# A change to a kernel

A Trainium2 kernel in raw Bass. Each change is traced through the code before it is run; then its result is given, and at the end why.

## The inputs

From the reference program:

~~~python
D_MODEL = 1024
BATCH = 1
SEQ = 256
DEPTH = 2
CHUNK = 64
N_EVEN = (DEPTH + 1) // 2
N_ODD = DEPTH // 2
EPS = 1e-6
NEG_INF = -1e30
HEAD_DIM = 64
A_HEADS = 8
A_KV_HEADS = 2
A_GROUP = A_HEADS // A_KV_HEADS
A_WINDOW = 128
A_WIN_CHUNKS = A_WINDOW // CHUNK
B_HEADS = 8
B_LEFT_CHUNKS = 8
B_MAX_REL = 256
A_Q_W = A_HEADS * HEAD_DIM
A_KV_W = A_KV_HEADS * HEAD_DIM
B_W = B_HEADS * HEAD_DIM
IN_W = A_Q_W + 2 * A_KV_W + 3 * B_W
IN_SPLITS = [A_Q_W, A_Q_W + A_KV_W, A_Q_W + 2 * A_KV_W, A_Q_W + 2 * A_KV_W + B_W, A_Q_W + 2 * A_KV_W + 2 * B_W]
MIX_W = A_Q_W + B_W
C_HEADS = 16
C_Q_LORA = 384
C_KV_LORA = 256
C_NOPE = 64
C_ROPE = 32
C_QK = C_NOPE + C_ROPE
C_V = 64
ROPE_THETA = 10000.0
Q_BLOCK = 128
D_FF = 2816
N_EXPERTS = 8
TOP_K = 2
EXPERT_FF = 3584
kernel_name = "hybrid_chunk_causal_swa_u2_mla_moe"
~~~

The reference program's inputs, by name, type and shape:

~~~text
x: float32 [1, 256, 1024]
ev_attn_norm: float32 [1, 1024]
ev_w_in: float32 [1, 1024, 2304]
ev_a_q_norm: float32 [1, 64]
ev_a_k_norm: float32 [1, 64]
ev_a_sinks: float32 [1, 8]
ev_b_q_norm: float32 [1, 64]
ev_b_k_norm: float32 [1, 64]
ev_b_rel_bias: float32 [1, 8, 513]
ev_w_out: float32 [1, 1024, 1024]
ev_ffn_norm: float32 [1, 1024]
ev_w_gate: float32 [1, 1024, 2816]
ev_w_up: float32 [1, 1024, 2816]
ev_w_down: float32 [1, 2816, 1024]
od_attn_norm: float32 [1, 1024]
od_w_dq: float32 [1, 1024, 384]
od_q_a_norm: float32 [1, 384]
od_w_uq: float32 [1, 384, 1536]
od_w_dkv: float32 [1, 1024, 288]
od_kv_a_norm: float32 [1, 256]
od_w_ukv: float32 [1, 256, 2048]
od_q_norm: float32 [1, 96]
od_k_norm: float32 [1, 96]
od_w_o: float32 [1, 1024, 1024]
od_ffn_norm: float32 [1, 1024]
od_router: float32 [1, 1024, 8]
od_e_gate: float32 [1, 8, 1024, 3584]
od_e_up: float32 [1, 8, 1024, 3584]
od_e_down: float32 [1, 8, 3584, 1024]
~~~

## The kernel

This version passes the check below. Parts that the changes do not touch are left out, as marked.

~~~python
from contextlib import ExitStack
import numpy as np
import concourse.bass as bass
from concourse import mybir
ALU = mybir.AluOpType
ACT = mybir.ActivationFunctionType
AX = mybir.AxisListType
F32 = mybir.dt.float32
F32R = mybir.dt.float32r
I32 = mybir.dt.int32
U32 = mybir.dt.uint32
P = 128
D = 1024
KD = D // P
SEQ = 256
TB = SEQ // P
CHUNK = 64
EPS = 1e-6
NEG = -1e30
HD = 64
A_HEADS, A_KV, B_HEADS = 8, 2, 8
IN_W = 2304
MAX_REL = 256
C_HEADS, C_NOPE, C_ROPE, C_V = 16, 64, 32, 64
C_QK = C_NOPE + C_ROPE
Q_LORA, KV_LORA = 384, 256
D_FF = 2816
N_EXP = 8
E_FF = 3584
CAP = 128
OVER = 3
SLOTS = N_EXP + OVER
NW = 512
RING = 7
PIECE = KD * NW
SPLITS = 4
QUARTER = PIECE // 4
LEAD = SPLITS
E_PLACES = 7 * (0, 1, 2, 3, 4) + (0, 1, 2, 3) + 9 * (0, 1, 2, 3, 4)
AHEAD = 4
HEADS0 = A_HEADS + B_HEADS
HEADS = HEADS0 + C_HEADS
KBUFS = 4
LANES = 128 + 256
CHUNKS = (2, 2, 2, 1)
A_Q, A_K, A_V, B_Q, B_K, B_V = 0, 512, 640, 768, 1280, 1792
C_ID, C_TRI, C_IOTA, C_DIST, C_MASK, C_ROT = 0, 128, 256, 384, 768, 1152
C_TOK = C_ROT + TB * 2 * C_ROPE
C_ALL = C_TOK + TB
G_FWD = {0: 0, 1: KD, 2: 2 * KD, 3: 3 * KD}
G_QA = 4 * KD
G_KVA = G_QA + Q_LORA // P
G_AQ = G_KVA + KV_LORA // P
G_AK, G_BQ, G_BK, G_CQ, G_CK = (G_AQ + i for i in range(1, 6))
G_ALL = G_CK + 1
def gain_rows(inputs):
    g = np.ones((G_ALL, P), np.float32)
    for n, name in enumerate(("ev_attn_norm", "ev_ffn_norm", "od_attn_norm", "od_ffn_norm")):
        g[G_FWD[n]:G_FWD[n] + KD] = inputs[name].reshape(KD, P)
    g[G_QA:G_KVA] = inputs["od_q_a_norm"].reshape(-1, P)
    g[G_KVA:G_AQ] = inputs["od_kv_a_norm"].reshape(-1, P)
    for row, name in ((G_AQ, "ev_a_q_norm"), (G_AK, "ev_a_k_norm"), (G_BQ, "ev_b_q_norm"), (G_BK, "ev_b_k_norm")):
        g[row, 0:HD] = inputs[name][0]
    for row, name in ((G_CQ, "od_q_norm"), (G_CK, "od_k_norm")):
        g[row, 0:C_NOPE] = inputs[name][0, 0:C_NOPE]
    return g
# ... lines 67 to 86 left out
def plan(w):
    pieces, quarters = [], []
    def add(stage, src, nk, n, place, kind="", c=0):
        per = 2 if n <= NW else 1
        first = len(quarters)
        for k in range(0, nk, per):
            quarters.append((len(pieces), k, min(per, nk - k)))
        pieces.append(dict(stage=stage, src=src, nk=nk, n=n, place=place, kind=kind, c=c, per=per,
                           q0=first, q1=len(quarters)))
    def cols(ap, c0, n):
        return ap[0, :, c0:c0 + n].rearrange("(k p) n -> p k n", p=P)
# ... lines 98 to 103 left out
    down = lambda c: w["w_down"][0, chunks[c][0]:sum(chunks[c]), :].rearrange("(k p) n -> p k n", p=P)
    for c, (c0, n) in enumerate(chunks):
        for kind, name in (("gate", "w_gate"), ("up", "w_up")):
# ... lines 107 to 115 left out
    for j, (stage, src, nk, n) in enumerate(small):
# ... lines 117 to 120 left out
def expert_order():
    order = []
    last = len(CHUNKS) - 1
    for c, parts in enumerate(CHUNKS):
        order += [("gate", c, p) for p in range(parts)] + [("up", c, p) for p in range(parts)]
        for d in [c - 1] * (c > 0) + [c] * (c == last):
            order += [("down", d, p) for p in range(CHUNKS[d])]
    return order
def place_of(q):
    return E_PLACES[q % len(E_PLACES)]
def same_place_before(q):
    return max(r for r in range(q - len(E_PLACES), q) if place_of(r) == place_of(q))
def trunk(nc, a, out):
    x_in, const = a["x"], a["const"]
    weights = {"w_in": a["ev_w_in"], "w_out": a["ev_w_out"], "w_gate": a["ev_w_gate"], "w_up": a["ev_w_up"],
               "w_down": a["ev_w_down"], "w_dq": a["od_w_dq"], "w_uq": a["od_w_uq"], "w_dkv": a["od_w_dkv"],
               "w_ukv": a["od_w_ukv"], "w_o": a["od_w_o"]}
    pieces, quarters = plan(weights)
    NQ = len(quarters)
    order = expert_order()
    EQ = 4 * len(order)
    NCH = len(CHUNKS)
    uses = [0] * RING
    for p in pieces:
        p["turn"] = uses[p["place"]]
        uses[p["place"]] += 1
    stage_pieces = lambda s: [n for n, p in enumerate(pieces) if p["stage"] == s]
    with ExitStack() as ctx:
        def sb(name, shape, dt=F32):
            return ctx.enter_context(nc.sbuf_tensor(name, shape, dt))
        def sem(name):
            return ctx.enter_context(nc.semaphore(name))
        ring = sb("ring", [P, RING, PIECE])
        w_hi = sb("w_hi", [P, SPLITS, QUARTER], F32R)
        w_lo = sb("w_lo", [P, SPLITS, QUARTER], F32R)
        xres = sb("xres", [P, TB, D])
        h = sb("h", [P, TB, D])
# ... lines 158 to 161 left out
        gs = sb("gs", [P, TB, NW])
        act_t = sb("act_t", [P, TB, NW])
        y = sb("y", [P, D])
        cst = sb("cst", [P, C_ALL])
        ones = sb("ones", [P, P])
        g_rows = sb("g_rows", [G_ALL, P])
# ... lines 168 to 171 left out
        eps = sb("eps", [P, 1])
        ss = sb("ss", [P, 68])
        rt = sb("rt", [P, 68])
# ... lines 175 to 181 left out
        NORM = 66
# ... lines 183 to 195 left out
        bias0 = scratch[:, 4608:4608 + B_HEADS * P].rearrange("p (h n) -> p h n", h=B_HEADS)
        bias1 = scratch[:, 5632:5632 + 2 * B_HEADS * P].rearrange("p (h n) -> p h n", h=B_HEADS)
        lat = y[:, 0:TB * Q_LORA].rearrange("p (t n) -> p t n", t=TB)
        lkv = gsf[:, 0:TB * (KV_LORA + C_ROPE)].rearrange("p (t n) -> p t n", t=TB)
        bank = [ctx.enter_context(nc.psum_tensor(f"bank{i}", [P, NW], F32)) for i in range(8)]
        arrived = [sem(f"arrived{i}") for i in range(RING)]
        hi_ready = sem("hi_ready")
        lo_ready = sem("lo_ready")
        quarter_used = sem("quarter_used")
        x_loaded = [sem("x_loaded_0"), sem("x_loaded_1")]
        consts_loaded = sem("consts_loaded")
        tables_loaded = sem("tables_loaded")
        rows_loaded = sem("rows_loaded")
        gains_loaded = sem("gains_loaded")
        ones_set = sem("ones_set")
        gains_turned = sem("gains_turned")
        gain_cols_ready = sem("gain_cols_ready")
        act_step = sem("act_step")
        dve_step = sem("dve_step")
        norm_sqrt = sem("norm_sqrt")
        rinv_ready = sem("rinv_ready")
        h_ready = sem("h_ready")
        hT_turned = sem("hT_turned")
        hT_hi_ready = sem("hT_hi_ready")
        hT_lo_ready = sem("hT_lo_ready")
        copied_act = sem("copied_act")
        copied_dve = sem("copied_dve")
# ... lines 223 to 267 left out
        def sources(g):
# ... lines 269 to 273 left out
            if g < HEADS0:
                b = g - A_HEADS
                return (lambda t: proj[:, t, B_Q + b * HD:B_Q + (b + 1) * HD],
                        lambda t: proj[:, t, B_K + b * HD:B_K + (b + 1) * HD],
                        lambda t: proj[:, t, B_V + b * HD:B_V + (b + 1) * HD], HD)
            c = g - HEADS0
            return (lambda t: qc[:, t, c * C_QK:(c + 1) * C_QK],
                    lambda t: kbuf[:, g % KBUFS, t, :],
                    lambda t: kv[:, t, c * 128 + C_NOPE:(c + 1) * 128], C_QK)
        def o_place(dst, g):
            m = g % HEADS0
            r = 64 * (m % 2)
            return dst[r:r + 64, m // 2, :]
        def o_psum(g):
            r = 64 * (g % 2)
            return bank[6 + g % 2][r:r + 64, 0:SEQ]
        route = sb("route", [P, 16, TB * N_EXP])
        pos_t = sb("pos_t", [P, TB, SLOTS + 1])
        gate_t = sb("gate_t", [P, TB, SLOTS + 1])
        cnt = sb("cnt", [P, 4, N_EXP])
# ... lines 294 to 310 left out
        h_rows = nc.dram_tensor("h_rows", (SEQ, D), F32, kind="Internal").ap()
# ... lines 312 to 340 left out
        FACTOR = {"in": (NORM, rinv_ready, 1), "dq": (NORM, rinv_ready, 3), "dkv": (NORM, rinv_ready, 3),
                  "uq": (2, lat_rinv, 1), "ukv": (4, lat_rinv, 1)}
        X_ADDS = {0: 0, 1: 4, 2: 8, 3: 12}
        block = ctx.enter_context(nc.Block())
        @block.sync
        def _(sp):
            sp.dma_start(cst[:, 0:C_DIST], const[:, 0:C_DIST]).then_inc(consts_loaded, 16)
            for half in range(2):
                cols = slice(half * NW, (half + 1) * NW)
                sp.dma_start(xres[:, :, cols], x_in[0].rearrange("(t p) d -> p t d", p=P)[:, :, cols])\
                  .then_inc(x_loaded[half], 16)
            sp.dma_start(g_rows[:, :], a["gains"]).then_inc(gains_loaded, 16)
            for n, p in enumerate(pieces):
                before = [m for m in range(n) if pieces[m]["place"] == p["place"]]
                if before:
                    sp.wait_ge(lo_ready, pieces[before[-1]]["q1"])
                if p["stage"] == "ffn" and p["place"] >= 5 and all(pieces[m]["stage"] != "ffn" for m in before):
                    sp.wait_ge(pv_done, HEADS0)
                dst = ring[:, p["place"], 0:p["nk"] * p["n"]].rearrange("p (k n) -> p k n", k=p["nk"])
                sp.dma_start(dst, p["src"]).then_inc(arrived[p["place"]], 16)
                if n == 0:
                    sp.dma_start(cst[:, C_DIST:], const[:, C_DIST:]).then_inc(tables_loaded, 16)
            def load(e, i, kind, c, part):
                at = sum(CHUNKS[:c]) * NW
                rows = D // CHUNKS[c]
                if kind == "down":
                    src = a["od_e_down"][0, bass.ds(e, 1), at + part * NW:at + (part + 1) * NW, :].rearrange(
                        "o (k p) n -> p (o k) n", p=P)
                else:
                    src = a["od_e_" + kind][0, bass.ds(e, 1), part * rows:(part + 1) * rows,
                                            at:at + CHUNKS[c] * NW].rearrange("o (k p) n -> p (o k) n", p=P)
                dst = ring[:, i % RING, :].rearrange("p (k n) -> p k n", k=src.shape[1])
                sp.dma_start(dst, src).then_inc(arrived[i % RING], 16)
            for i, (kind, c, part) in enumerate(order):
                if i < RING:
                    before = [m for m in range(len(pieces)) if pieces[m]["place"] == i]
                    sp.wait_ge(lo_ready, pieces[before[-1]]["q1"])
                    if i == 5:
                        sp.wait_ge(pv_done, HEADS)
                else:
                    sp.wait_ge(lo_ready, NQ + 4 * (i - RING + 1))
                load(0, i, kind, c, part)
                if i == RING - 1:
                    sp.wait_ge(x_added, X_ADDS[3])
                    sp.dma_start(out[0].rearrange("(t p) d -> p t d", p=P), xres[:, :, :]).then_inc(x_stored, 16)
            with sp.Fori(1, N_EXP) as e:
                for i, (kind, c, part) in enumerate(order):
                    sp.wait_ge(lo_ready, e * EQ + (NQ + 4 * (i - RING + 1)))
                    load(e, i, kind, c, part)
            sp.wait_ge(route_ready, 1)
            over = sp.value_load(ids[0:1, 3:4], min_val=0, max_val=OVER)
            sp.wait_ge(spare_ready, 1)
            with sp.If(over > 0):
                with sp.Fori(0, over) as o:
                    e = sp.value_load(ids[0:1, bass.ds(o, 1)], min_val=0, max_val=N_EXP - 1)
                    for i, (kind, c, part) in enumerate(order):
                        sp.wait_ge(lo_ready, o * EQ + (N_EXP * EQ + NQ + 4 * (i - RING + 1)))
                        load(e, i, kind, c, part)
            slots = over + N_EXP
            for i in range((AHEAD + 3) // 4):
                sp.wait_ge(lo_ready, slots * EQ + (NQ + 4 * (i + 1 - RING)))
                load(0, i, *order[i])
            sp.wait_ge(x_stored, 16)
        def experts_pe(pe, three, turn_norm):
            turn_norm(3)
            pe.wait_ge(hT_lo_ready, 4 * KD)
            for k in range(KD):
                es = slice(k * N_EXP, (k + 1) * N_EXP)
                mm = three(bank[4][0:N_EXP, 0:SEQ], aT_hi[:, 0, es], aT_lo[:, 0, es], hT_hi[:, k, :], hT_lo[:, k, :],
                           k == 0, k == KD - 1)
            mm.then_inc(logits_done, 1)
            pe.wait_ge(logits_copied, 1)
            for t in range(TB):
                mm = pe.transpose(bank[4][:, SEQ + t * N_EXP:SEQ + (t + 1) * N_EXP],
# ... lines 415 to 427 left out
            def place():
                for t in range(TB):
                    mm = pe.matmul(bank[7][:, 0:2], oh[:, t, 0:CAP], pick_t[:, t, :], start=(t == 0), stop=(t == 1))
                mm.then_inc(placed, 1)
            def turn_rows():
                for k in range(KD):
                    mm = pe.transpose(bank[1 + k // 4 * 2][:, (k % 4) * P:(k % 4 + 1) * P],
                                      he[:, k * P:(k + 1) * P], ident)
                    if k % 4 == 3:
                        mm.then_inc(rows_turned, 1)
            def out(b):
                return bank[b][:, :].rearrange("p (a n) -> p a n", a=4)
# ... lines 440 to 460 left out
            with pe.Fori(0, slots) as s:
                def turn(c):
                    pe.wait_ge(e_hidden, s * NCH + (c + 1))
                    for part in range(CHUNKS[c]):
                        for b in range(4):
                            mm = pe.transpose(bank[6 + part][:, b * P:(b + 1) * P],
                                              y[:, part * NW + b * P:part * NW + (b + 1) * P], ident)
                    mm.then_inc(e_turned, 1)
                for i, (kind, c, part) in enumerate(order):
# ... lines 470 to 480 left out
                    if kind == "up" and c == 1 and whole:
                        pe.wait_ge(slot_ready, s + 2)
                        pe.wait_ge(e_aT_lo, s * NCH + 1)
                        place()
                    if kind == "up" and c == NCH - 1:
                        pe.wait_ge(gathered, s * 16 + 32)
                        turn_rows()
                    if kind == "gate" and c and whole:
                        if c == 2:
                            pe.wait_ge(idx_ready, s + 2)
                        turn(c - 1)
                pe.wait_ge(e_lo, s * 2 + 4)
        @block.tensor
        def _(pe):
            def three(dst, hi, lo, whi, wlo, first, final):
                pe.matmul(dst, hi, whi, start=first, stop=False)
                pe.matmul(dst, lo, whi, start=False, stop=False)
                return pe.matmul(dst, hi, wlo, start=False, stop=final)
            def product(q, dst, s_hi, s_lo):
                n, k0, kn = quarters[q]
                p = pieces[n]
                pe.wait_ge(lo_ready, q + 1)
                for k in range(k0, k0 + kn):
                    for t in range(TB):
                        for o in range(0, p["n"], NW):
                            m = min(NW, p["n"] - o)
                            at = (k - k0) * p["n"] + o
                            mm = three(dst(t, o // NW)[:, 0:m], s_hi(k, t), s_lo(k, t),
                                       w_hi[:, q % SPLITS, at:at + m], w_lo[:, q % SPLITS, at:at + m],
                                       *flags(p, k))
                mm.then_inc(quarter_used, 1)
                return mm
            def flags(p, k):
                if p["kind"] != "down":
                    return k == 0, k == p["nk"] - 1
                lastc = max(x["c"] for x in pieces if x["kind"] == "down")
                return k == 0 and p["c"] == 0, k == p["nk"] - 1 and p["c"] == lastc
            def sT(buf):
                return lambda k, t: buf[:, k, t * P:(t + 1) * P]
            def turn_norm(n):
                for b in range(4):
                    if n == 0:
                        pe.wait_ge(x_loaded[b // 2], 16)
                    else:
                        pe.wait_ge(x_added, X_ADDS[n] - 2 * TB + TB * (b // 2 + 1))
                    for kk in range(2):
                        for t in range(TB):
                            k = 2 * b + kk
                            at = kk * SEQ + t * P
                            mm = pe.transpose(bank[b][:, at:at + P], xres[:, t, k * P:(k + 1) * P], ident)
                    mm.then_inc(hT_turned, 1)
            def projection(stage, s_hi, s_lo):
                for i, c in stage_lin(stage):
                    if i >= 2:
                        prev = lin[i - 2]
                        pe.wait_ge(copied_act, prev["na"])
                        pe.wait_ge(copied_dve, prev["nd"])
                    p = pieces[c["piece"]]
                    for q in range(p["q0"], p["q1"]):
                        product(q, lambda t, half: bank[4 + 2 * (i % 2) + t], s_hi, s_lo)
            def attention(g0, g1):
                for i in range(g0, g1 + 5):
                    if i < g1:
                        qs, ks, _, w = sources(i)
                        if i == A_HEADS:
                            pe.wait_ge(normed_pool, 1)
                        if i >= HEADS0:
                            pe.wait_ge(k_ready, i - HEADS0 + 1)
                        for j, src in enumerate((qs(0), qs(1), ks(0), ks(1))):
                            mm = pe.transpose(bank[i % 2][0:w, j * P:(j + 1) * P], src, ident)
                        mm.then_inc(qk_turned, 1)
                    j = i - 1
                    if g0 <= j < g1:
                        w = sources(j)[3]
                        pe.wait_ge(qkT_ready, j + 1)
                        if j >= 2:
                            pe.wait_ge(max_ready, j - 1)
                        s = bank[2 + j % 2]
                        buf = qkT[0:w, j % 2, :]
                        pe.matmul(s[:, 0:P], buf[:, 0:P], buf[:, SEQ:SEQ + P], start=True, stop=True)
                        pe.matmul(s[:, P:LANES], buf[:, P:SEQ], buf[:, SEQ:2 * SEQ], start=True, stop=True)\
                          .then_inc(scored, 1)
                    j = i - 4
                    if g0 <= j < g1:
                        pe.wait_ge(p_ready, j + 1)
                        for m in range(3):
                            mm = pe.transpose(bank[4 + j % 2][:, m * P:(m + 1) * P],
                                              pn[:, j % 2, m * P:(m + 1) * P], ident)
                        mm.then_inc(p_turned, 1)
                    j = i - 5
                    if g0 <= j < g1:
                        vs = sources(j)[2]
                        pe.wait_ge(pT_ready, j + 1)
                        if j >= 2:
                            pe.wait_ge(o_lo, j - 1)
                        o = o_psum(j)
                        pe.matmul(o, vs(0), pT[:, j % 2, 0:SEQ], start=True, stop=False)
                        pe.matmul(o[:, P:SEQ], vs(1), pT[:, j % 2, SEQ:LANES], start=False, stop=True)\
                          .then_inc(pv_done, 1)
            def ffn():
                chunks = max(pieces[n]["c"] for n in stage_pieces("ffn")) + 1
                width = [min(NW, D_FF - c * NW) for c in range(chunks)]
                def turn(c):
                    pe.wait_ge(hidden_ready, c + 1)
                    for b in range(width[c] // P):
                        for t in range(TB):
                            at = (b % 2) * SEQ + t * P
                            mm = pe.transpose(bank[2 * (c % 2) + b // 2][:, at:at + P],
                                              act_t[:, t, b * P:(b + 1) * P], ident)
                    mm.then_inc(hidden_turned, 1)
                for n in stage_pieces("ffn"):
                    p = pieces[n]
                    c = p["c"]
                    if p["kind"] == "gate" and c >= 1:
                        pe.wait_ge(hidden_ready, c)
                    if p["kind"] == "up" and c >= 1:
                        pe.wait_ge(aT_lo_ready, c)
                    if p["kind"] == "down":
                        if c == chunks - 1:
                            turn(c)
                        pe.wait_ge(aT_lo_ready, c + 1)
                    base = {"gate": 2 * (c % 2), "up": 2 - 2 * (c % 2), "down": 4}[p["kind"]]
                    for q in range(p["q0"], p["q1"]):
                        if p["kind"] == "down":
                            product(q, lambda t, half: bank[4 + 2 * t + half], sT(aT_hi), sT(aT_lo))
                        else:
                            product(q, lambda t, half: bank[base + t], sT(hT_hi), sT(hT_lo))
                    if p["kind"] == "up" and c == 0 or p["kind"] == "down" and c < chunks - 2:
                        turn(c if p["kind"] == "up" else c + 1)
            pe.wait_ge(consts_loaded, 16)
            pe.wait_ge(gains_loaded, 16)
            pe.transpose(bank[7][:, 0:G_ALL], g_rows[:, :], ident[0:G_ALL, 0:G_ALL]).then_inc(gains_turned, 1)
            turn_norm(0)
            pe.wait_ge(hT_lo_ready, KD)
            projection("in", sT(hT_hi), sT(hT_lo))
            pe.wait_ge(queries_ready, 1)
            attention(0, HEADS0)
            pe.wait_ge(o_lo, HEADS0)
            projection("out", sT(hT_hi), sT(hT_lo))
            turn_norm(1)
            pe.wait_ge(hT_lo_ready, 2 * KD)
            ffn()
            turn_norm(2)
            pe.wait_ge(hT_lo_ready, 3 * KD)
            projection("dq", sT(hT_hi), sT(hT_lo))
            projection("dkv", sT(hT_hi), sT(hT_lo))
            pe.wait_ge(copied_act, lin[stage_lin("dkv")[-1][0]]["na"])
            pe.wait_ge(copied_dve, lin[stage_lin("dkv")[-1][0]]["nd"])
            for k in range(5):
                for t in range(TB):
                    src = lat[:, t, k * P:(k + 1) * P] if k < 3 else lkv[:, t, (k - 3) * P:(k - 2) * P]
                    mm = pe.transpose(bank[k // 2][:, (k % 2) * SEQ + t * P:(k % 2) * SEQ + (t + 1) * P],
                                      src, ident)
            mm.then_inc(lat_turned, 1)
            pe.wait_ge(lat_lo, 5)
# ... lines 636 to 644 left out
        def eights(ap):
            return ap.rearrange("p (a n) -> p a n", a=8)
        def experts_act(act, norm):
# ... lines 648 to 661 left out
            def take_gathered(first):
                for m in range(2):
                    act.wait_ge(rows_turned, first + m)
                    act.activation(hT_hi[:, 4 * m:4 * m + 4, 0:CAP],
                                   bank[1 + 2 * m][:, :].rearrange("p (a n) -> p a n", a=4), ACT.Copy)\
                       .then_inc(e_hi, 1)
# ... lines 668 to 670 left out
            for q in range(AHEAD):
                i, j = q // 4, q % 4
                if j == 0:
                    act.wait_ge(arrived[i], 16 * (uses[i] + 1))
                act.activation(e_hi_at[q], eights(ring[:, i, j * QUARTER:(j + 1) * QUARTER]), ACT.Copy)\
                   .then_inc(hi_ready, 1)
            with act.Fori(0, slots) as s:
                def split(q):
                    i, j = q // 4, q % 4
                    if j == 0:
                        turn = i // RING + 1
                        act.wait_ge(arrived[i % RING], s * (16 * len(order) // RING) + 16 * (uses[i % RING] + turn))
                    act.wait_ge(quarter_used, s * EQ + (NQ + same_place_before(q) + 1))
                    act.activation(e_hi_at[place_of(q)], eights(ring[:, i % RING, j * QUARTER:(j + 1) * QUARTER]),
                                   ACT.Copy).then_inc(hi_ready, 1)
                def turned(c):
                    act.wait_ge(e_turned, s * NCH + (c + 1))
                    for part in range(CHUNKS[c]):
                        o = act.activation(eT_hi[:, part * NW:(part + 1) * NW], bank[6 + part][:, :], ACT.Copy)
                    o.then_inc(e_aT_hi, 1)
# ... lines 691 to 718 left out
        def _(act):
            step = [0]
            def link(ins):
                step[0] += 1
                ins.then_inc(act_step, 1)
                act.wait_ge(act_step, step[0])
            split = [0]
            def split_to(q1):
                while split[0] < min(q1, NQ):
                    q = split[0]
                    n, k0, kn = quarters[q]
                    p = pieces[n]
                    if k0 == 0:
                        act.wait_ge(arrived[p["place"]], 16 * (p["turn"] + 1))
                    if q >= SPLITS:
                        act.wait_ge(quarter_used, q - SPLITS + 1)
                    m = kn * p["n"]
                    at = k0 * p["n"]
                    act.activation(w_hi[:, q % SPLITS, 0:m], ring[:, p["place"], at:at + m], ACT.Copy)\
                       .then_inc(hi_ready, 1)
                    split[0] += 1
            def load_rows():
                for dst, keys in ((bias0, P), (bias1, 2 * P)):
                    src = bass.AP(a["ev_b_rel_bias"].tensor, MAX_REL + 1 - P,
                                  [[1, P], [2 * MAX_REL + 1, B_HEADS], [1, keys]])
                    act.dma_start(dst, src).then_inc(braw_loaded, 16)
                act.dma_start(sinks[:, :], a["ev_a_sinks"].to_broadcast([P, A_HEADS])).then_inc(rows_loaded, 16)
                act.dma_start(gq[:, :], a["od_q_norm"].to_broadcast([P, C_QK])).then_inc(rows_loaded, 16)
                act.dma_start(gk[:, :], a["od_k_norm"].to_broadcast([P, C_QK])).then_inc(rows_loaded, 16)
            def norm(n):
                if n == 0:
                    act.wait_ge(gain_cols_ready, 1)
                for k in range(KD):
                    if k % 2 == 0:
                        act.wait_ge(hT_turned, 4 * n + k // 2 + 1)
                    act.activation(hT_hi[:, k, :], bank[k // 2][:, (k % 2) * SEQ:(k % 2 + 1) * SEQ], ACT.Copy,
                                   scale=g_cols[:, G_FWD[n] + k:G_FWD[n] + k + 1]).then_inc(hT_hi_ready, 1)
                if n == 0:
                    split_to(LEAD)
                    load_rows()
                    act.wait_ge(x_loaded[0], 16)
                    act.wait_ge(x_loaded[1], 16)
                    act.wait_ge(ones_set, 1)
                else:
                    act.wait_ge(x_added, X_ADDS[n])
                for t in range(TB):
                    sq = act.activation(h[:, t, :], xres[:, t, :], ACT.Square, accum_out=ss[:, NORM + t:NORM + t + 1])
                link(sq)
                act.activation(rt[:, NORM:NORM + TB], ss[:, NORM:NORM + TB], ACT.Sqrt, bias=eps[:, 0:1],
                               scale=1.0 / D).then_inc(norm_sqrt, 1)
            def projection(stage, then=None):
                for i, c in stage_lin(stage):
                    p = pieces[c["piece"]]
                    for q in range(p["q0"], p["q1"]):
                        split_to(q + LEAD)
                    if not c["add"]:
                        act.wait_ge(quarter_used, p["q1"])
                        scale = 1.0
                        if stage in FACTOR:
                            col, ready, n = FACTOR[stage]
                            act.wait_ge(ready, n)
                            scale = rinv[:, col:col + 1]
                        act.activation(dest[stage](0, c["j"], c["n"]), bank[4 + 2 * (i % 2)][:, 0:c["n"]],
                                       ACT.Copy, scale=scale).then_inc(copied_act, 1)
                    if then is not None:
                        then(c["j"], lin[i])
            def attention(g0, g1):
                act.wait_ge(rows_loaded, 48)
                for i in range(g0, g1 + 5):
                    if i < g1:
                        w = sources(i)[3]
                        q_col, k_col = ((G_AQ, G_AK) if i < A_HEADS else (G_BQ, G_BK) if i < HEADS0
                                        else (G_CQ, G_CK))
                        act.wait_ge(qk_turned, i + 1)
                        for at, col in ((0, q_col), (SEQ, k_col)):
                            o = act.activation(qkT[0:w, i % 2, at:at + SEQ], bank[i % 2][0:w, at:at + SEQ],
                                               ACT.Copy, scale=g_cols[0:w, col:col + 1])
                        o.then_inc(qkT_ready, 1)
                    j = i - 2
                    if g0 <= j < g1:
                        act.wait_ge(max_ready, j + 1)
                        b = j % 2
                        act.activation(sc[j % 3][:, 0:P], sc[j % 3][:, 0:P], ACT.Exp, bias=nmax[:, b, 0:1],
                                       accum_out=esum[:, b, 0:1])
                        e = act.activation(sc[j % 3][:, P:LANES], sc[j % 3][:, P:LANES], ACT.Exp, bias=nmax[:, b, 1:2],
                                           accum_out=esum[:, b, 1:2])
                        if j < A_HEADS:
                            e = act.activation(esum[:, b, 2:4], nmax[:, b, 0:2], ACT.Exp,
                                               bias=sinks[:, j:j + 1])
                        e.then_inc(exp_ready, 1)
                    j = i - 4
                    if g0 <= j < g1:
                        act.wait_ge(p_turned, j + 1)
                        act.activation(pT[:, j % 2, :], bank[4 + j % 2][:, 0:LANES], ACT.Copy)\
                           .then_inc(pT_ready, 1)
                    j = i - 5
                    if g0 <= j < g1:
                        act.wait_ge(pv_done, j + 1)
                        act.activation(o_place(hT_hi, j), o_psum(j), ACT.Copy).then_inc(o_hi, 1)
            def ffn():
                for n in stage_pieces("ffn"):
                    p = pieces[n]
                    c = p["c"]
                    if p["kind"] == "down" and p["q1"] == pieces[stage_pieces("ffn")[-1]]["q1"]:
                        turned(c)
                    for q in range(p["q0"], p["q1"]):
                        split_to(q + LEAD)
                    if p["kind"] == "gate":
                        act.wait_ge(quarter_used, p["q1"])
                        act.wait_ge(rinv_ready, 2)
                        for t in range(TB):
                            s = act.activation(gs[:, t, 0:p["n"]], bank[2 * (c % 2) + t][:, 0:p["n"]], ACT.Silu,
                                               scale=rinv[:, NORM + t:NORM + t + 1])
                        s.then_inc(silu_ready, 1)
                    if p["kind"] == "up" and c == 0 or p["kind"] == "down" and c < ffn_chunks - 2:
                        turned(c if p["kind"] == "up" else c + 1)
            ffn_chunks = (D_FF + NW - 1) // NW
            def turned(c):
                act.wait_ge(hidden_turned, c + 1)
                for m in range(min(NW, D_FF - c * NW) // (2 * P)):
                    o = act.activation(aT_hi[:, 2 * m:2 * m + 2, :].rearrange("p a n -> p (a n)"),
                                       bank[2 * (c % 2) + m][:, :], ACT.Copy)
                o.then_inc(aT_hi_ready, 1)
# ... lines 842 to 889 left out
            for dst, src in ((hf[:, 0:16 * C_QK], qc[:, 0, :]), (gsf[:, 0:10 * C_QK], qc[:, 1, 0:10 * C_QK]),
                             (y[:, 0:6 * C_QK], qc[:, 1, 10 * C_QK:])):
                act.activation(dst, src, ACT.Square).then_inc(squared, 1)
            def key_squares(j, chunk):
                act.wait_ge(copied_act, chunk["na"])
                act.wait_ge(copied_dve, chunk["nd"])
                if j == 0:
                    act.wait_ge(head_ss, 3)
                for t in range(TB):
                    nope = kv[:, t, j * NW:(j + 1) * NW].rearrange("p (h n) -> p h n", h=4)[:, :, 0:C_NOPE]
                    at = (2 * j + t) * 4 * C_NOPE
                    o = act.activation(hf[:, at:at + 4 * C_NOPE].rearrange("p (h n) -> p h n", h=4), nope,
                                       ACT.Square)
                o.then_inc(squared, 1)
# ... lines 904 to 924 left out
        def experts_dve(dve, norm, link):
            R = lambda i: route[:, i, :].rearrange("p (t e) -> p t e", e=N_EXP)
# ... lines 927 to 992 left out
            def take_placed():
                dve.tensor_copy(idx_next, bank[7][:, 0:1])
                dve.tensor_copy(gate_next, bank[7][:, 1:2]).then_inc(idx_ready, 1)
            dve.wait_ge(placed, 1)
            take_placed()
            def take_gathered(first):
                for m in range(2):
                    dve.wait_ge(e_hi, first + m)
                    dve.tensor_tensor(hT_lo[:, 4 * m:4 * m + 4, 0:CAP],
                                      bank[1 + 2 * m][:, :].rearrange("p (a n) -> p a n", a=4),
                                      hT_hi[:, 4 * m:4 * m + 4, 0:CAP].bitcast(F32), ALU.subtract).then_inc(e_lo, 1)
# ... lines 1004 to 1010 left out
                def split(q):
                    i, j = q // 4, q % 4
                    dve.wait_ge(hi_ready, s * EQ + (NQ + q + 1))
                    dve.tensor_tensor(e_lo_at[place_of(q)], eights(ring[:, i % RING, j * QUARTER:(j + 1) * QUARTER]),
                                      e_hi_at[place_of(q)].bitcast(F32), ALU.subtract).then_inc(lo_ready, 1)
                def turned(c):
                    dve.wait_ge(e_aT_hi, s * NCH + (c + 1))
                    for part in range(CHUNKS[c]):
                        at = slice(part * NW, (part + 1) * NW)
                        o = dve.tensor_tensor(eT_lo[:, at], bank[6 + part][:, :], eT_hi[:, at].bitcast(F32),
                                              ALU.subtract)
                    o.then_inc(e_aT_lo, 1)
# ... lines 1023 to 1053 left out
        def _(dve):
            step = [0]
            def mark(ins):
                step[0] += 1
                ins.then_inc(dve_step, 1)
                return step[0]
            def link(ins):
                step[0] += 1
                ins.then_inc(dve_step, 1)
                dve.wait_ge(dve_step, step[0])
            split = [0]
            def split_to(q1):
                while split[0] < min(q1, NQ):
                    q = split[0]
                    n, k0, kn = quarters[q]
                    p = pieces[n]
                    m = kn * p["n"]
                    at = k0 * p["n"]
                    dve.wait_ge(hi_ready, q + 1)
                    dve.tensor_tensor(w_lo[:, q % SPLITS, 0:m], ring[:, p["place"], at:at + m],
                                      w_hi[:, q % SPLITS, 0:m].bitcast(F32), ALU.subtract).then_inc(lo_ready, 1)
                    split[0] += 1
            def norm(n):
                if n == 0:
                    dve.wait_ge(gains_turned, 1)
                    link(dve.tensor_copy(g_cols[:, :], bank[7][:, 0:G_ALL]))
                    dve.tensor_scalar(g_cols[:, G_AQ:G_AQ + 1], g_cols[:, G_AQ:G_AQ + 1], HD ** -0.5, None, ALU.mult)
                    dve.tensor_scalar(g_cols[:, G_BQ:G_BQ + 1], g_cols[:, G_BQ:G_BQ + 1], HD ** -0.5, None, ALU.mult)\
                       .then_inc(gain_cols_ready, 1)
                    dve.wait_ge(gain_cols_ready, 1)
                for k in range(KD):
                    dve.wait_ge(hT_hi_ready, KD * n + 2 * (k // 2) + 2)
                    dve.scalar_tensor_tensor(hT_lo[:, k, :], bank[k // 2][:, (k % 2) * SEQ:(k % 2 + 1) * SEQ],
                                             g_cols[:, G_FWD[n] + k:G_FWD[n] + k + 1], hT_hi[:, k, :].bitcast(F32),
                                             ALU.mult, ALU.subtract).then_inc(hT_lo_ready, 1)
                if n == 0:
                    split_to(LEAD)
                dve.wait_ge(norm_sqrt, n + 1)
                dve.reciprocal(rinv[:, NORM:NORM + TB], rt[:, NORM:NORM + TB]).then_inc(rinv_ready, 1)
                dve.wait_ge(rinv_ready, n + 1)
            def projection(stage, then=None):
                for i, c in stage_lin(stage):
                    p = pieces[c["piece"]]
                    for q in range(p["q0"], p["q1"]):
                        split_to(q + LEAD)
                    dve.wait_ge(quarter_used, p["q1"])
                    if not c["add"]:
                        d, src = dest[stage](1, c["j"], c["n"]), bank[5 + 2 * (i % 2)][:, 0:c["n"]]
                        if stage in FACTOR:
                            col = FACTOR[stage][0] + 1
                            o = dve.tensor_scalar(d, src, rinv[:, col:col + 1], None, ALU.mult)
                        else:
                            o = dve.tensor_copy(d, src)
                        o.then_inc(copied_dve, 1)
                        if then is not None:
                            then(c["j"])
                    else:
                        for t in range(TB):
                            xs = xres[:, t, c["j"] * NW:(c["j"] + 1) * NW]
                            dve.tensor_tensor(xs, xs, bank[4 + 2 * (i % 2) + t][:, :], ALU.add).then_inc(x_added, 1)
            def attention(g0, g1):
                dve.wait_ge(rows_loaded, 48)
                dve.wait_ge(tables_loaded, 16)
                for i in range(g0, g1 + 5):
                    n, j = i - 3, i - 1
# ... lines 1119 to 1176 left out
            def turned(c):
                dve.wait_ge(aT_hi_ready, c + 1)
                for m in range(min(NW, D_FF - c * NW) // (2 * P)):
                    two = lambda b: b[:, 2 * m:2 * m + 2, :].rearrange("p a n -> p (a n)")
                    o = dve.tensor_tensor(two(aT_lo), bank[2 * (c % 2) + m][:, :], two(aT_hi).bitcast(F32),
                                          ALU.subtract)
                o.then_inc(aT_lo_ready, 1)
            def ffn():
                for n in stage_pieces("ffn"):
                    p = pieces[n]
                    c = p["c"]
                    if p["kind"] == "down" and n == stage_pieces("ffn")[-1]:
                        turned(c)
                    for q in range(p["q0"], p["q1"]):
                        split_to(q + LEAD)
                    if p["kind"] == "up":
                        dve.wait_ge(quarter_used, p["q1"])
                        dve.wait_ge(silu_ready, c + 1)
                        for t in range(TB):
                            o = dve.scalar_tensor_tensor(act_t[:, t, 0:p["n"]], bank[2 - 2 * (c % 2) + t][:, 0:p["n"]],
                                                         rinv[:, NORM + t:NORM + t + 1], gs[:, t, 0:p["n"]],
                                                         ALU.mult, ALU.mult)
                        o.then_inc(hidden_ready, 1)
                    if p["kind"] == "up" and c == 0 or p["kind"] == "down" and c < ffn_chunks - 2:
                        turned(c if p["kind"] == "up" else c + 1)
                dve.wait_ge(quarter_used, p["q1"])
                for half in range(2):
                    for t in range(TB):
                        xs = xres[:, t, half * NW:(half + 1) * NW]
                        dve.tensor_tensor(xs, xs, bank[4 + 2 * t + half][:, :], ALU.add).then_inc(x_added, 1)
            dve.memset(eps[:, :], EPS)
            dve.memset(ones[:, :], 1.0).then_inc(ones_set, 1)
            dve.wait_ge(x_loaded[0], 16)
            dve.wait_ge(x_loaded[1], 16)
            dve.wait_ge(consts_loaded, 16)
            norm(0)
            def in_sums(j):
# ... lines 1214 to 1235 left out
                if j == 4:
                    dve.wait_ge(head_sqrt, 2)
                    dve.reciprocal(rinv[:, 20:52], rt[:, 20:52]).then_inc(head_rinv, 1)
            projection("in", in_sums)
            attention(0, HEADS0)
# ... lines 1241 to 1252 left out
            dve.wait_ge(lat_ss, 1)
            dve.reciprocal(rinv[:, 2:6], rt[:, 2:6]).then_inc(lat_rinv, 1)
            dve.wait_ge(lat_rinv, 1)
            for t in range(TB):
                cos, sin = (cst[:, C_ROT + 64 * t + c:C_ROT + 64 * t + c + 16] for c in (0, C_ROPE))
                src = lkv[:, t, KV_LORA:]
                dve.wait_ge(gains_loaded, 16)
                link(dve.tensor_tensor(src, src, gk[:, C_NOPE:], ALU.mult))
                k1, k2 = src[:, 0:16], src[:, 16:32]
# ... lines 1262 to 1291 left out
            dve.wait_ge(head_sqrt, 3)
            dve.reciprocal(rinv[:, 32:64], rt[:, 32:64]).then_inc(head_rinv, 1)
            dve.reciprocal(rinv[:, 0:32], rt[:, 0:32]).then_inc(dve_rinv, 1)
            dve.wait_ge(dve_rinv, 1)
            link(dve.tensor_scalar(rinv[:, 0:32], rinv[:, 0:32], C_QK ** -0.5, None, ALU.mult))
# ... lines 1297 to 1300 left out
        def _(pool):
            pool.wait_ge(tables_loaded, 16)
            pool.wait_ge(braw_loaded, 32)
            for raw, c0, keys in ((bias0, C_MASK, P), (bias1, C_MASK + P, 2 * P)):
# ... lines 1305 to 1314 left out
            def link(ins):
                step[0] += 1
                ins.then_inc(pool_step, 1)
                pool.wait_ge(pool_step, step[0])
            def row_sum(dst, src, tmp):
                link(pool.tensor_tensor(tmp[:, :, 0:4], src[:, :, 0:4], src[:, :, 4:8], ALU.add))
                link(pool.tensor_tensor(tmp[:, :, 4:6], tmp[:, :, 0:2], tmp[:, :, 2:4], ALU.add))
                return pool.tensor_tensor(dst.unsqueeze(2), tmp[:, :, 4:5], tmp[:, :, 5:6], ALU.add)
            def make_k(c):
                if c >= KBUFS:
                    pool.wait_ge(qk_turned, HEADS0 + c - KBUFS + 1)
                b = (HEADS0 + c) % KBUFS
                for t in range(TB):
                    r = rinv[:, 32 + 16 * t + c:33 + 16 * t + c]
                    pool.tensor_scalar(kbuf[:, b, t, 0:C_NOPE], kv[:, t, c * 128:c * 128 + C_NOPE], r, None,
                                       ALU.mult)
                    o = pool.tensor_scalar(kbuf[:, b, t, C_NOPE:], kr[:, t, :], r, None, ALU.mult)
                o.then_inc(k_ready, 1)
# ... lines 1333 to 1343 left out
            def gather():
                pool.indirect_dma_start(he, None, h_rows, bass.IndirectOffsetOnAxis(ap=idx_next, axis=0))\
                    .then_inc(gathered, 16)
# ... lines 1347 to 1351 left out
            R = lambda i: route[:, i, :].rearrange("p (t e) -> p t e", e=N_EXP)
# ... lines 1353 to 1384 left out
_INS = ["x", "ev_w_in", "ev_a_sinks", "ev_b_rel_bias", "ev_w_out", "ev_w_gate", "ev_w_up", "ev_w_down", "od_w_dq",
        "od_w_uq", "od_w_dkv", "od_w_ukv", "od_q_norm", "od_k_norm", "od_w_o", "od_ffn_norm", "od_router",
        "od_e_gate", "od_e_up", "od_e_down"]
def kernel(**inputs):
# ... lines 1389 to 1395 left out
    for name, v in given.items():
        arrays[f"in_{name}_dram"] = v
        args[name] = nc.dram_tensor(f"in_{name}_dram", v.shape, mybir.dt.from_np(v.dtype), kind="ExternalInput").ap()
    out = nc.dram_tensor("out_0_dram", (1, SEQ, D), F32, kind="ExternalOutput").ap()
# ... lines 1400 to 1403 left out
~~~

## The check

Each version is built for the chip and then run in the instruction-level simulator with its race detector on. The run must end, and the outputs must be finite and agree with the reference within bounds. A version can fail by a data race, a semaphore race, a deadlock, NaN or inf, wrong values, a read of memory that it has not written, or a refusal by the build. The simulator fills memory that was never written with NaN and refuses most reads of bytes that still belong to an earlier tile. The race detector takes semaphore waits and drains, with what follows from them, as order. Queue order serves between TensorE's matmuls and transposes, except in the row-tile case below; on another engine it does not order a compute instruction's write after an earlier compute instruction's read, whatever the distance. It also counts as data races, when nothing orders them, two engines on one PSUM bank and 32-partition quadrant, reads included; two matmuls from different row tiles of one tiling mode into one bank and quadrant; and two Pool instructions in which different Q7 cores both read or both write the same 16 partitions, the cores being counted from each operand's start partition. A wait on an engine's compute instruction covers its earlier compute instructions. Most reads of SBUF or PSUM bytes last written under another tensor's name are refused, padding included.

## Change 1, to the kernel above

~~~diff
--- before.py
+++ after.py
@@ -141,6 +141,7 @@
     EQ = 4 * len(order)
     NCH = len(CHUNKS)
     uses = [0] * RING
+    uses[0] = -1
     for p in pieces:
         p["turn"] = uses[p["place"]]
         uses[p["place"]] += 1
@@ -199,6 +200,7 @@
         lkv = gsf[:, 0:TB * (KV_LORA + C_ROPE)].rearrange("p (t n) -> p t n", t=TB)
         bank = [ctx.enter_context(nc.psum_tensor(f"bank{i}", [P, NW], F32)) for i in range(8)]
         arrived = [sem(f"arrived{i}") for i in range(RING)]
+        first_arrived = [sem(f"first_arrived{j}") for j in range(4)]
         hi_ready = sem("hi_ready")
         lo_ready = sem("lo_ready")
         quarter_used = sem("quarter_used")
@@ -208,6 +210,7 @@
         rows_loaded = sem("rows_loaded")
         gains_loaded = sem("gains_loaded")
         ones_set = sem("ones_set")
+        eps_set = sem("eps_set")
         gains_turned = sem("gains_turned")
         gain_cols_ready = sem("gain_cols_ready")
         act_step = sem("act_step")
@@ -284,6 +287,8 @@
             m = g % HEADS0
             r = 64 * (m % 2)
             return dst[r:r + 64, m // 2, :]
+        def gate_bank(c):
+            return 2 * (c % 2) if c else 4
         def o_psum(g):
             r = 64 * (g % 2)
             return bank[6 + g % 2][r:r + 64, 0:SEQ]
@@ -349,8 +354,13 @@
                 cols = slice(half * NW, (half + 1) * NW)
                 sp.dma_start(xres[:, :, cols], x_in[0].rearrange("(t p) d -> p t d", p=P)[:, :, cols])\
                   .then_inc(x_loaded[half], 16)
-            sp.dma_start(g_rows[:, :], a["gains"]).then_inc(gains_loaded, 16)
+                for j in (2 * half, 2 * half + 1):
+                    sp.dma_start(ring[:, 0, j * QUARTER:(j + 1) * QUARTER].rearrange("p (k n) -> p k n", k=2),
+                                 pieces[0]["src"][:, 2 * j:2 * j + 2, :]).then_inc(first_arrived[j], 16)
             for n, p in enumerate(pieces):
+                if n == 0:
+                    sp.dma_start(cst[:, C_DIST:], const[:, C_DIST:]).then_inc(tables_loaded, 16)
+                    continue
                 before = [m for m in range(n) if pieces[m]["place"] == p["place"]]
                 if before:
                     sp.wait_ge(lo_ready, pieces[before[-1]]["q1"])
@@ -358,8 +368,6 @@
                     sp.wait_ge(pv_done, HEADS0)
                 dst = ring[:, p["place"], 0:p["nk"] * p["n"]].rearrange("p (k n) -> p k n", k=p["nk"])
                 sp.dma_start(dst, p["src"]).then_inc(arrived[p["place"]], 16)
-                if n == 0:
-                    sp.dma_start(cst[:, C_DIST:], const[:, C_DIST:]).then_inc(tables_loaded, 16)
             def load(e, i, kind, c, part):
                 at = sum(CHUNKS[:c]) * NW
                 rows = D // CHUNKS[c]
@@ -403,8 +411,8 @@
             sp.wait_ge(x_stored, 16)
         def experts_pe(pe, three, turn_norm):
             turn_norm(3)
-            pe.wait_ge(hT_lo_ready, 4 * KD)
             for k in range(KD):
+                pe.wait_ge(hT_lo_ready, 3 * KD + k + 1)
                 es = slice(k * N_EXP, (k + 1) * N_EXP)
                 mm = three(bank[4][0:N_EXP, 0:SEQ], aT_hi[:, 0, es], aT_lo[:, 0, es], hT_hi[:, k, :], hT_lo[:, k, :],
                            k == 0, k == KD - 1)
@@ -492,6 +500,7 @@
                 pe.wait_ge(e_lo, s * 2 + 4)
         @block.tensor
         def _(pe):
+            normed = {stage_pieces(s)[0]: n for n, s in enumerate(("in", "ffn", "dq"))}
             def three(dst, hi, lo, whi, wlo, first, final):
                 pe.matmul(dst, hi, whi, start=first, stop=False)
                 pe.matmul(dst, lo, whi, start=False, stop=False)
@@ -500,6 +509,8 @@
                 n, k0, kn = quarters[q]
                 p = pieces[n]
                 pe.wait_ge(lo_ready, q + 1)
+                if n in normed:
+                    pe.wait_ge(hT_lo_ready, KD * normed[n] + k0 + kn)
                 for k in range(k0, k0 + kn):
                     for t in range(TB):
                         for o in range(0, p["n"], NW):
@@ -599,7 +610,7 @@
                         if c == chunks - 1:
                             turn(c)
                         pe.wait_ge(aT_lo_ready, c + 1)
-                    base = {"gate": 2 * (c % 2), "up": 2 - 2 * (c % 2), "down": 4}[p["kind"]]
+                    base = {"gate": gate_bank(c), "up": 2 - 2 * (c % 2), "down": 4}[p["kind"]]
                     for q in range(p["q0"], p["q1"]):
                         if p["kind"] == "down":
                             product(q, lambda t, half: bank[4 + 2 * t + half], sT(aT_hi), sT(aT_lo))
@@ -611,17 +622,14 @@
             pe.wait_ge(gains_loaded, 16)
             pe.transpose(bank[7][:, 0:G_ALL], g_rows[:, :], ident[0:G_ALL, 0:G_ALL]).then_inc(gains_turned, 1)
             turn_norm(0)
-            pe.wait_ge(hT_lo_ready, KD)
             projection("in", sT(hT_hi), sT(hT_lo))
             pe.wait_ge(queries_ready, 1)
             attention(0, HEADS0)
             pe.wait_ge(o_lo, HEADS0)
             projection("out", sT(hT_hi), sT(hT_lo))
             turn_norm(1)
-            pe.wait_ge(hT_lo_ready, 2 * KD)
             ffn()
             turn_norm(2)
-            pe.wait_ge(hT_lo_ready, 3 * KD)
             projection("dq", sT(hT_hi), sT(hT_lo))
             projection("dkv", sT(hT_hi), sT(hT_lo))
             pe.wait_ge(copied_act, lin[stage_lin("dkv")[-1][0]]["na"])
@@ -728,7 +736,9 @@
                     q = split[0]
                     n, k0, kn = quarters[q]
                     p = pieces[n]
-                    if k0 == 0:
+                    if n == 0:
+                        act.wait_ge(first_arrived[q], 16)
+                    elif k0 == 0:
                         act.wait_ge(arrived[p["place"]], 16 * (p["turn"] + 1))
                     if q >= SPLITS:
                         act.wait_ge(quarter_used, q - SPLITS + 1)
@@ -747,14 +757,19 @@
                 act.dma_start(gk[:, :], a["od_k_norm"].to_broadcast([P, C_QK])).then_inc(rows_loaded, 16)
             def norm(n):
                 if n == 0:
+                    act.dma_start(g_rows[:, :], a["gains"]).then_inc(gains_loaded, 16)
+                    act.wait_ge(eps_set, 1)
+                    act.activation(rt[:, 0:1], eps[:, 0:1], ACT.Sqrt)
+                    split_to(1)
                     act.wait_ge(gain_cols_ready, 1)
                 for k in range(KD):
+                    if n == 0 and k % 2 == 0 and k:
+                        split_to(k // 2 + 1)
                     if k % 2 == 0:
                         act.wait_ge(hT_turned, 4 * n + k // 2 + 1)
                     act.activation(hT_hi[:, k, :], bank[k // 2][:, (k % 2) * SEQ:(k % 2 + 1) * SEQ], ACT.Copy,
                                    scale=g_cols[:, G_FWD[n] + k:G_FWD[n] + k + 1]).then_inc(hT_hi_ready, 1)
                 if n == 0:
-                    split_to(LEAD)
                     load_rows()
                     act.wait_ge(x_loaded[0], 16)
                     act.wait_ge(x_loaded[1], 16)
@@ -827,7 +842,7 @@
                         act.wait_ge(quarter_used, p["q1"])
                         act.wait_ge(rinv_ready, 2)
                         for t in range(TB):
-                            s = act.activation(gs[:, t, 0:p["n"]], bank[2 * (c % 2) + t][:, 0:p["n"]], ACT.Silu,
+                            s = act.activation(gs[:, t, 0:p["n"]], bank[gate_bank(c) + t][:, 0:p["n"]], ACT.Silu,
                                                scale=rinv[:, NORM + t:NORM + t + 1])
                         s.then_inc(silu_ready, 1)
                     if p["kind"] == "up" and c == 0 or p["kind"] == "down" and c < ffn_chunks - 2:
@@ -1081,13 +1096,14 @@
                     dve.tensor_scalar(g_cols[:, G_BQ:G_BQ + 1], g_cols[:, G_BQ:G_BQ + 1], HD ** -0.5, None, ALU.mult)\
                        .then_inc(gain_cols_ready, 1)
                     dve.wait_ge(gain_cols_ready, 1)
+                    split_to(1)
                 for k in range(KD):
+                    if n == 0 and k % 2 == 0 and k:
+                        split_to(k // 2 + 1)
                     dve.wait_ge(hT_hi_ready, KD * n + 2 * (k // 2) + 2)
                     dve.scalar_tensor_tensor(hT_lo[:, k, :], bank[k // 2][:, (k % 2) * SEQ:(k % 2 + 1) * SEQ],
                                              g_cols[:, G_FWD[n] + k:G_FWD[n] + k + 1], hT_hi[:, k, :].bitcast(F32),
                                              ALU.mult, ALU.subtract).then_inc(hT_lo_ready, 1)
-                if n == 0:
-                    split_to(LEAD)
                 dve.wait_ge(norm_sqrt, n + 1)
                 dve.reciprocal(rinv[:, NORM:NORM + TB], rt[:, NORM:NORM + TB]).then_inc(rinv_ready, 1)
                 dve.wait_ge(rinv_ready, n + 1)
@@ -1204,7 +1220,7 @@
                     for t in range(TB):
                         xs = xres[:, t, half * NW:(half + 1) * NW]
                         dve.tensor_tensor(xs, xs, bank[4 + 2 * t + half][:, :], ALU.add).then_inc(x_added, 1)
-            dve.memset(eps[:, :], EPS)
+            dve.memset(eps[:, :], EPS).then_inc(eps_set, 1)
             dve.memset(ones[:, :], 1.0).then_inc(ones_set, 1)
             dve.wait_ge(x_loaded[0], 16)
             dve.wait_ge(x_loaded[1], 16)
~~~

### Trace

1. The hunks, in order.
- `uses[0] = -1`: shifts `turn` and the final `uses` for ring place 0, which feed the `arrived[0]` thresholds.
- New semaphores `first_arrived[0..3]` and `eps_set`.
- `gate_bank(c)`: 4 for c = 0, else 2*(c%2).
- SP: `g_rows` load removed. Piece 0 becomes four DMAs into `ring[:, 0, ...]`. The tables DMA moves before a `continue`.
- `experts_pe`: one wait on `hT_lo_ready` per k, in place of 4*KD.
- PE: `normed` dictionary, wait inside `product`, FFN gate base, three whole-norm waits removed.
- ACT: piece 0 waits, `g_rows` DMA, warm-up Sqrt into `rt[:, 0:1]`, interleaved `split_to`, Silu bank.
- DVE: interleaved `split_to`, `eps_set` increment.

2. Counts of `arrived[0]`. SP no longer increments `arrived[0]` for n = 0. With place 0, piece 0 gets turn -1, and the next piece at place 0 gets turn 0, hence a wait for 16*(0+1) = 16, which its own DMA supplies as the first increment. At the end `uses[0]` equals the real number of increments. The expert prefetch waits `16 * (uses[i] + 1)`, and the loop adds s*(16*21//7) = 48 per slot, with len(order) = 3*(2+2+2+1) = 21. One fewer DMA and one fewer in `uses` agree. Place 0 and width 512 for piece 0 stand partly in the omitted lines of plan; the printed KD = 8 and QUARTER = 1024 = 2*512 match quarters of two k each.

3. Piece 0 data. DMA j writes columns j*1024 to (j+1)*1024, shape [128, 2, 512], from `src[:, 2*j:2*j+2, :]`. ACT waits `first_arrived[q]` ≥ 16 for q = 0..3 and then reads `k0 * p["n"]` = 2q*512, the same columns. Each semaphore has one DMA, so a full 16 means landed, as the Trainium skill's DMA page says. DVE reads the same quarter after `hi_ready` q+1, so it inherits that order. The next user of place 0 still waits `lo_ready` ≥ pieces[0]["q1"], because `before` still includes piece 0. Closed.

4. Can the startup lock? ACT issues the gains DMA first, with no wait before it. DVE memsets eps (`eps_set`), so ACT's Sqrt proceeds, then `split_to(1)` waits only for SP data. PE needs `consts_loaded` and `gains_loaded`, transposes, and increments `gains_turned`. DVE copies, scales and increments `gain_cols_ready`, and does `split_to(1)`, needing `hi_ready` 1, which ACT gave before waiting for `gain_cols_ready`.
First trip: ACT makes hT_hi 0 and 1; DVE waits 2 and makes hT_lo 0 and 1. At k = 2 both call `split_to(2)`; ACT's comes ahead of its k = 2 work and needs only `first_arrived[1]`. At k = 6 both reach `split_to(4)`. PE's `turn_norm(0)` waits only for x. No cycle. After the norm both engines hold split = 4, the former LEAD, so the later `split_to(q + LEAD)` sequence is unchanged.

5. Warm-up Sqrt. It reads eps after `eps_set`, so the bytes are written. Does its write to `rt[:, 0:1]` collide with later writers of `rt`? `link(sq)` waits on a later ACT instruction, which covers the Sqrt; the norm Sqrt then increments `norm_sqrt`, and DVE waits on it. Later writers in ACT's program follow that link. The operand is [128, 1] SBUF fp32 on ACT, legal. No `act_step` increment is added, so the step counts hold.

6. PE starting "in" early. `normed` maps the first "in" piece to 0. Quarter 0 waits `hT_lo_ready` 0+0+2, quarter 3 waits 8. DVE's increment for k follows its wait on `hT_hi_ready`, so hT_hi and hT_lo for both k are covered. Meanwhile ACT and DVE read banks 0-3. The first product uses banks 4 and 5; the second chunk uses 6 and 7, after all eight are ready. Bank 7's gain copy was linked before any hT_lo. No shared bank.

7. FFN gate 0. `turn_norm(1)` waits `x_added` 4-4+2 = 2 for b < 2 and 4 for b ≥ 2, so every "out" reader of banks 4-7 is finished. Gate 0 now writes 4 and 5 while the norm still reads 0-3, where the old base of 0 would have collided with them. Its last quarter waits 8+8 = 16, all of norm 1. Up 0 then writes 2 and 3, free by that wait. `turn(0)` writes 0 and 1, also free.

8. Can down's first matmul overwrite gate 0 in banks 4 and 5 while Silu still reads? ACT reads `bank[gate_bank(c) + t]` after `quarter_used`, then `silu_ready` 1. DVE waits `silu_ready` c+1 before `hidden_ready` 1. PE's `turn(0)` runs right after up 0 and waits `hidden_ready` 1; down also waits `aT_lo_ready` c+1. So Silu is ordered first. Down starts with `k == 0 and p["c"] == 0`, overwriting the gate values. Gate 1 goes to 2 and 3 after `hidden_ready` 1, as before; up 1 to 0 and 1 after `aT_lo_ready` 1.

9. Does the removed 2*KD wait starve anything? The "out" projection splits up to q1+3, so three FFN quarters are ready during the norm; the fourth split comes in `ffn()`, after the norm. The norm waits for no FFN product, so PE merely waits at the fourth `lo_ready`.

10. "dq": `turn_norm(2)` waits 6 then 8 on `x_added`, so FFN's final reads of 4-7 are done. The quarters wait 16+2 up to 24, and the products use 4-7 only. "dkv" follows dq on PE, after all 24. Closed.

11. Router. For k, the wait is 24+k+1, matching DVE's increment. Bank 4 was released by `x_added` 12 in `turn_norm(3)`. Is `aT_lo[:, 0, es]` still covered at k = 0? Its writer is in omitted lines of experts_dve. The old wait followed norm 3's loop, which for n = 3 contains only hT_lo work; any write that its last increment covered came before the loop, hence before its first increment too. The same holds for aT_hi through `hT_hi_ready`. The later, lower threshold loses nothing visible.

12. `g_rows` has one writer and PE reads it after `gains_loaded` 16; DVE's later wait on that semaphore still holds. Five more semaphores against the 256 on the core, of which some are reserved, is small growth, though the full total is partly unseen.

13. Forecast: no fault found. The riskiest access is gate 0's move to banks 4 and 5, which down accumulates into; `pe.wait_ge(hidden_ready, c + 1)` in `turn(0)`, resting on `silu_ready`, closes it. The remaining doubt is the unseen plan of piece 0. A pass is expected.

Verdict before the run: it passes the check (chance of passing: 91 in 100).

### Result

The version passed the check. It also gave the right result on a Trainium2 chip.

## Why change 1 passed

A near version failed with a data race:

~~~text
PsumBankConflict: PSUM bank conflict (core 0): PE WRITE(bank1) and the earlier Activation READ(bank1) both use PSUM bank 1, partitions 0-31, and nothing orders them: the earlier instruction is Activation instruction #168 and engine PE is only synchronized with Activation instructions through #166.
Prior Instruction I-4038 : ACT Activation out=[dt.float32r@hT_hi_set+768:[[2048, 128], [1, 256]]] in=[dt.float32@bank1_set+256:[[512, 128], [1, 256]], 0, dt.float32@g_cols_set+11:[[43, 128], [1, 1]], 0] func=ActivationFunctionType.Copy  update:S[hT_hi_ready]++1
[cut]
~~~

From that version to this one:

~~~diff
--- before.py
+++ after.py
@@ -288,4 +288,6 @@
             r = 64 * (m % 2)
             return dst[r:r + 64, m // 2, :]
+        def gate_bank(c):
+            return 2 * (c % 2) if c else 4
         def o_psum(g):
             r = 64 * (g % 2)
@@ -609,5 +611,5 @@
                             turn(c)
                         pe.wait_ge(aT_lo_ready, c + 1)
-                    base = {"gate": 2 * (c % 2), "up": 2 - 2 * (c % 2), "down": 4}[p["kind"]]
+                    base = {"gate": gate_bank(c), "up": 2 - 2 * (c % 2), "down": 4}[p["kind"]]
                     for q in range(p["q0"], p["q1"]):
                         if p["kind"] == "down":
@@ -841,5 +843,5 @@
                         act.wait_ge(rinv_ready, 2)
                         for t in range(TB):
-                            s = act.activation(gs[:, t, 0:p["n"]], bank[2 * (c % 2) + t][:, 0:p["n"]], ACT.Silu,
+                            s = act.activation(gs[:, t, 0:p["n"]], bank[gate_bank(c) + t][:, 0:p["n"]], ACT.Silu,
                                                scale=rinv[:, NORM + t:NORM + t + 1])
                         s.then_inc(silu_ready, 1)
~~~

The risk is the first FFN gate product. With the whole-norm wait gone, `product` starts after only `KD * normed[n] + k0 + kn` = 8 + 0 + 2 = 10 increments of `hT_lo_ready`, while ACT and DVE may still read the norm's transposes in banks 1-3.

In the near version gate 0 had base `2 * (c % 2)` = 0, so t = 0 and t = 1 wrote banks 0 and 1. Ten increments cover k = 0 and 1, which are bank 0 only. The message fits: hT_hi offset 768 is k = 3, `g_cols` column 11 is `G_FWD[1]` + 3, the read lies in bank 1, and PE was synchronized only through ACT #166, which is k = 1.

`gate_bank(0)` = 4 moves gate 0 to banks 4 and 5. Their "out" readers are finished through `turn_norm(1)`'s wait for `x_added` 4. Silu reads the same `gate_bank(c)`, and `hidden_ready`, resting on `silu_ready`, orders that read before down 0 overwrites the banks. Up 0, in banks 2 and 3, follows gate 0's last quarter, which waits for 16.

The deciding rule, that two engines on one PSUM bank and quadrant need an order, stands in the message, the check and the Trainium skill. The original kernel was protected by `pe.wait_ge(hT_lo_ready, 2 * KD)`.

The trace in hindsight. The forecast was right. Step 7 decided it: it put gate 0 in banks 4 and 5, and said that base 0 would have met the norm still reading 0-3, which is the near version's failure. Step 8 closed the new risk, down 0 overwriting the gate values under Silu.

The recounted values agree: waits of 10 to 16 for gate 0, 18 to 24 for "dq", `x_added` 2 and 4, 48 arrivals per slot, three FFN quarters split ahead.

Steps 2, 11 and 12 rested partly on left-out lines: the piece order in plan, the writer of `aT_lo`, the semaphore total. The pass settles these for the simulator, and the chip run gave the right result.

To carry over. When a wait for a whole stage is split into waits per quarter, check the PSUM banks the early product writes as well as its operands: the shorter wait, or another wait ahead of the product, must also cover every other engine still reading those banks in the quadrants the product writes, or the product must go to banks already released.
